# A change to a kernel

A Trainium2 kernel in raw Bass for eight cores. Each change is traced through the code before it is run; then its result is given, and at the end why.

## The inputs

From the reference program:

~~~python
D_MODEL = 1024
BATCH = 16
SEQ = 2048
DEPTH = 2
N_MIXERS = 2
N_HGRN_LAYERS = (DEPTH + N_MIXERS - 1) // N_MIXERS
N_CONV_LAYERS = DEPTH // N_MIXERS
MEM_LEN = 256
HGRN_HEADS = 8
HGRN_DIM = D_MODEL // HGRN_HEADS
HGRN_CHUNK = 64
CONV_WIDTH = 31
XATTN_HEADS = 4
XATTN_DIM = D_MODEL // XATTN_HEADS
D_FF = 2816
RMS_EPS = 1e-6
LN_EPS = 1e-5
kernel_name = "hgrn2_conformer_conv_interleaved_macaron_memxattn"
def setup_inputs(seed: int = 0) -> dict:
    key = jax.random.key(seed)
    ks = iter(jax.random.split(key, 40))
    D, F, L = D_MODEL, D_FF, DEPTH
    nA, nB = N_HGRN_LAYERS, N_CONV_LAYERS
    def w(shape, fan_in):
        return jax.random.normal(next(ks), shape, jnp.float32) * (fan_in ** -0.5)
    def gain(shape):
        return 1.0 + 0.02 * jax.random.normal(next(ks), shape, jnp.float32)
    def bias(shape):
        return 0.02 * jax.random.normal(next(ks), shape, jnp.float32)
    return {
        "x": jax.random.normal(next(ks), (BATCH, SEQ, D), jnp.float32),
        "mem": jax.random.normal(next(ks), (BATCH, MEM_LEN, D), jnp.float32),
        "ffn1_norm": gain((L, D)),
        "ffn1_w_in": w((L, D, 2 * F), D),
        "ffn1_w_out": w((L, F, D), F),
        "mix_norm": gain((L, D)),
        "hgrn_w_in": w((nA, D, 4 * D), D),
        "hgrn_head_norm": gain((nA, D)),
        "hgrn_w_out": w((nA, D, D), D),
        "hgrn_lb_logits": 0.1 * jax.random.normal(next(ks), (nA + 1, D), jnp.float32),
        "conv_w_in": w((nB, D, 2 * D), D),
        "conv_b_in": bias((nB, 2 * D)),
        "conv_dw": w((nB, CONV_WIDTH, D), CONV_WIDTH),
        "conv_dw_b": bias((nB, D)),
        "conv_ln_g": gain((nB, D)),
        "conv_ln_b": bias((nB, D)),
        "conv_w_out": w((nB, D, D), D),
        "conv_b_out": bias((nB, D)),
        "xattn_norm": gain((L, D)),
        "xattn_wq": w((L, D, D), D),
        "xattn_wkv": w((L, D, 2 * D), D),
        "xattn_wo": w((L, D, D), D),
        "ffn2_norm": gain((L, D)),
        "ffn2_w_in": w((L, D, 2 * F), D),
        "ffn2_w_out": w((L, F, D), F),
        "mem_norm": gain((D,)),
        "final_norm": gain((D,)),
    }
~~~

## The kernel

This version passes the check below. Parts that the changes do not touch are left out, as marked.

~~~python
import math
import numpy as np
import concourse.bass as bass
import concourse.mybir as mybir
from concourse.bass_utils import run_bass_kernel_spmd
F32 = mybir.dt.float32
BF16 = mybir.dt.bfloat16
AF = mybir.ActivationFunctionType
ALU = mybir.AluOpType
D = 1024
KC = 8
FF = 2816
FC = 22
MEM = 256
CW = 31
PAD = 32
N_CORES = 8
RMS_EPS = 1e-6
# ... lines 19 to 33 left out
class Meter:
# ... lines 35 to 43 left out
    def transpose(self, out, in_, identity):
        k = 4.0 if in_.dtype == F32 else 1.0
        self._set(max(60.0, k * in_.shape[0] * 0.4167 + 8), 230.0)
    def activation(self, out, in_, func, bias=0.0, scale=1.0, accum_out=None):
        p = sum(0.0 if type(a) in (int, float) else 93.0 for a in (bias, scale))
        q = 0.0 if accum_out is None else 190.0
        self._set(90 + p + q + 0.833 * cols(in_), 180.0, TABLES.get(func, 0))
    def _dve(self, n, rate, fixed=160.0):
        self._set(fixed + n * rate, 90.0)
    def tensor_tensor(self, out, in0, in1, op):
        self._dve(cols(out), 0.52 if narrow(out, in0, in1) else 1.04)
    def scalar_tensor_tensor(self, out, in0, scalar, in1, op0, op1):
        self._dve(cols(out), 1.04, 120.0 if cols(out) <= 128 else 160.0)
    def tensor_scalar(self, out, in0, scalar1, scalar2, op0, op1=None):
        two = 0.5 if onchip(out, in0) else 1.0
        self._dve(cols(out), 1.04 * two * (0.5 if narrow(out, in0) else 1.0))
    def tensor_copy(self, out, in_):
        two = 0.5 if onchip(out, in_) else 1.0
        self._dve(cols(out), 1.04 * two * (0.5 if narrow(out, in_) else 1.0))
    def reciprocal(self, out, in_):
        self._dve(cols(out), 6.25)
# ... lines 65 to 72 left out
    def dma_start(self, out, in_, allow_slow_non_contiguous=False):
        n = out.shape[0] * cols(out)
        self._set(60.0, 2000.0 + n * 4 / 230.0)
# ... lines 76 to 108 left out
class Prog:
# ... lines 110 to 114 left out
        self.place = []
        self.meter = Meter()
    def bank(self, pin=False):
        self.groups.append([])
        self.place.append(0)
        return len(self.groups) - 1
    def unpin(self, b):
        pass
    def op(self, eng, fn, reads=(), writes=(), dma=False):
        idx = len(self.ops)
        deps = set()
        for k in reads:
            w = self.last_w.get(k)
            if w is not None:
                deps.add(w)
        for k in writes:
            w = self.last_w.get(k)
            if w is not None:
                deps.add(w)
            deps.update(self.readers.get(k, ()))
        for k in reads:
            self.readers.setdefault(k, []).append(idx)
        opens = -1
        for k in writes:
            self.last_w[k] = idx
            self.readers[k] = []
        for k in set(reads) | set(writes):
            if k[0] == "ps":
                if not self.groups[k[1]]:
                    opens = k[1]
                self.groups[k[1]].append(idx)
        deps.discard(idx)
        m = self.meter
        fn(m)
        busy, late = m.busy, m.late
        if dma and eng == "pool":
            busy = 900.0
        elif eng == "pool":
            busy *= 2.0
        self.ops.append(dict(eng=eng, fn=fn, deps=deps, dma=dma, signal=False, busy=busy, late=late, table=m.table, opens=opens))
        return idx
# ... lines 156 to 159 left out
        after = [[] for _ in range(n)]
# ... lines 161 to 264 left out
    def emit(self, sems, dma_sems):
# ... lines 266 to 277 left out
        for e in ENGS:
            for o in per_eng[e]:
                if o["dma"]:
# ... lines 281 to 284 left out
                    o["sem"] = ("dma", s)
                    o["val"] = slot_cnt[s]
                elif o["signal"]:
                    cnt[e] += 1
                    o["sem"] = ("eng", e)
                    o["val"] = cnt[e]
        def semobj(s):
            return dma_sems[s[1]] if s[0] == "dma" else sems[s[1]]
        def run(eng_name, eng):
            waited = {}
            for o in per_eng[eng_name]:
                need = {}
                for d in o["deps"]:
                    p = ops[d]
                    if p["eng"] == "pe" and eng_name == "pe" and not p["dma"] and not o["dma"]:
# ... lines 300 to 303 left out
                if o["dma"] and o["prev"] > 0:
# ... lines 305 to 307 left out
                for s, v in sorted(need.items()):
                    if waited.get(s, 0) >= v:
                        continue
                    eng.wait_ge(semobj(s), v)
                    waited[s] = v
                ins = o["fn"](eng)
                if o["dma"]:
# ... lines 315 to 317 left out
            for o in per_eng[eng_name]:
                if o["dma"]:
                    s = o["sem"]
                    if waited.get(s, 0) < o["val"]:
                        eng.wait_ge(semobj(s), o["val"])
                        waited[s] = o["val"]
        return run
class ABuf:
    def __init__(self, arena, off_bytes, n, dtype):
        esz = 4 if dtype == F32 else 2
        assert off_bytes % 4 == 0
        nb = n * esz
        assert nb % 4 == 0
        self.off = off_bytes
        self.esz = esz
        self.n = n
        a = arena[:, off_bytes // 4:(off_bytes + nb) // 4]
        self.ap = a if dtype == F32 else a.bitcast(BF16)
        assert tuple(self.ap.shape) == (128, n), (self.ap.shape, n)
    def keys(self, lo=0, hi=None):
        hi = self.n if hi is None else hi
        b0 = self.off + lo * self.esz
        b1 = self.off + hi * self.esz
        return [("pg", i) for i in range(b0 // PG, (b1 - 1) // PG + 1)]
class Carver:
    def __init__(self, arena, nbytes):
        self.arena = arena
# ... lines 345 to 349 left out
    def take(self, n, dtype):
        esz = 4 if dtype == F32 else 2
        nb = (n * esz + PG - 1) // PG * PG
        assert self.off + nb <= self.nbytes, ("arena overflow", self.off, nb, self.nbytes)
        b = ABuf(self.arena, self.off, n, dtype)
        self.off += nb
        return b
def build(T=2048, NSEQ=2, stages=None, dump=None):
    NT = T // 128
    NB = T // 512
    ALL = ["ffn1_0", "mix_0", "xattn_0", "ffn2_0", "ffn1_1", "mix_1", "xattn_1", "ffn2_1", "final"]
    stages = ALL if stages is None else stages
# ... lines 362 to 364 left out
    x_d = din("x", [NSEQ, T, D])
    mem_d = din("mem", [NSEQ, MEM, D])
    ffn_norm_d = [din("ffn1_norm", [2, D]), din("ffn2_norm", [2, D])]
# ... lines 368 to 371 left out
    hg_hn_d = din("hgrn_head_norm", [1, D])
    hg_wout_d = din("hgrn_w_out", [1, D, D])
    hg_lb_d = din("hgrn_lb_logits", [2, D])
    cv_win_d = din("conv_w_in", [1, D, 2 * D])
    cv_bin_d = din("conv_b_in", [1, 2 * D])
    cv_dw_d = din("conv_dw", [1, CW, D])
    cv_dwb_d = din("conv_dw_b", [1, D])
    cv_lng_d = din("conv_ln_g", [1, D])
    cv_lnb_d = din("conv_ln_b", [1, D])
# ... lines 381 to 386 left out
    mem_norm_d = din("mem_norm", [D])
    fin_norm_d = din("final_norm", [D])
    y_d = nc.dram_tensor("y", [NSEQ, T, D], F32, kind="ExternalOutput").ap()
    dbg_d = nc.dram_tensor("dbg", [128, 8, 512], F32, kind="ExternalOutput").ap() if dump is not None else None
    HNT_B = KC * T * 2
    ARENA_B = HNT_B + 87 * 1024
    from contextlib import ExitStack
    es = ExitStack()
    with es:
        def sb(name, shape, dt):
            return es.enter_context(nc.sbuf_tensor(name, list(shape), dt))
        h = sb("h", [128, NT, D], F32)
        arena = sb("arena", [128, ARENA_B // 4], F32)
        gB = sb("gB", [128, 2, D], F32)
        hn_tok = sb("hn_tok", [128, 2, D], BF16)
        junk = sb("junk", [128, D], BF16)
        ident = sb("ident", [128, 128], BF16)
        identf = sb("identf", [128, 128], F32)
# ... lines 405 to 408 left out
        stat = sb("stat", [128, 3, 32], F32)
        vecs = sb("vecs", [128, 16, 8], F32)
        dwT = sb("dwT", [128, KC, CW], F32)
        memnT = sb("memnT", [128, KC, MEM], BF16)
        eg = sb("eg", [128, 3, 4], F32)
        ps = es.enter_context(nc.psum_tensor("ps", [128, 8, 512], F32))
# ... lines 415 to 417 left out
        P = Prog()
        CV = Carver(arena, ARENA_B)
        CV.base = HNT_B
        hnT_buf = ABuf(arena, 0, KC * T, BF16)
        hnT = hnT_buf.ap.rearrange("p (c t) -> p c t", t=T)
        memt_buf = ABuf(arena, ARENA_B - 8192, 2 * D, F32)
        memt = memt_buf.ap.rearrange("p (t d) -> p t d", d=D)
        dwtok_buf = ABuf(arena, ARENA_B - 8192 - 4096, D, F32)
        dwtok = dwtok_buf.ap[0:CW, :]
        V_LB, V_OML, V_NOML, V_HN, V_BA, V_BG, V_DWB, V_LNG, V_LNB, V_L0, V_L1, V_BT, V_NH, V_LC = range(14)
        def psk(b):
            return [("ps", b)]
        def psb(b):
# ... lines 431 to 439 stand in the diff
        P.op("pool", lambda e: e.memset(onesf[:], 1.0), writes=["onesf"])
        P.op("pool", lambda e: e.tensor_copy(out=ones[:], in_=onesf[:]), reads=["onesf"], writes=["ones"])
        P.op("pool", lambda e: e.affine_select(out=onesf[:], in_=onesf[:], pattern=[[1, 128]], compare_op=ALU.is_ge, fill=0.0, base=0, channel_multiplier=-1), reads=["onesf"], writes=["onesf"])
        P.op("pool", lambda e: e.tensor_copy(out=maskT[:], in_=onesf[:]), reads=["onesf"], writes=["maskT"])
        P.op("pool", lambda e: e.memset(rmask[:], 1.0), writes=["rmask"])
# ... lines 445 to 472 stand in the diff
            P.op("act", lambda e: e.activation(out=stat[:, 1, 0:n], in_=stat[:, 0, 0:n], func=AF.Sqrt, bias=RMS_EPS, scale=1.0 / D), reads=[("ss", c) for c in range(n)], writes=["sd"])
            P.op("dve", lambda e: e.reciprocal(out=stat[:, 2, 0:n], in_=stat[:, 1, 0:n]), reads=["sd"], writes=["rstd"])
        def begin_norm(gain_src):
            g = gslot[0] % 2
            gslot[0] += 1
            load_gain(g, gain_src)
            return g
        def block_rstd(blk):
            c0 = blk * 4
            for tt in range(c0, c0 + 4):
                norm_stats(h[:, tt, :], tt, [("h", tt)])
            P.op("act", lambda e: e.activation(out=stat[:, 1, c0:c0 + 4], in_=stat[:, 0, c0:c0 + 4], func=AF.Sqrt, bias=RMS_EPS, scale=1.0 / D), reads=[("ss", c) for c in range(c0, c0 + 4)], writes=[("sd", blk)])
            P.op("dve", lambda e: e.reciprocal(out=stat[:, 2, c0:c0 + 4], in_=stat[:, 1, c0:c0 + 4]), reads=[("sd", blk)], writes=[("rstd", blk)])
        def norm_block(blk, g, skip_rstd=False):
            if not skip_rstd:
                block_rstd(blk)
            for tt in range(blk * 4, blk * 4 + 4):
                s = tt % 2
                P.op("dve", lambda e, tt=tt, s=s: e.scalar_tensor_tensor(out=hn_tok[:, s, :], in0=h[:, tt, :], scalar=stat[:, 2, tt:tt + 1], in1=gB[:, g, :], op0=ALU.mult, op1=ALU.mult),
                     reads=[("h", tt), ("rstd", blk), ("gB", g)], writes=[("hn_tok", s)])
                b = P.bank()
                for c in range(KC):
                    P.op("pe", lambda e, c=c, s=s, b=b: e.transpose(out=psb16(b)[:, c * 128:(c + 1) * 128], in_=hn_tok[:, s, c * 128:(c + 1) * 128], identity=ident[:]),
                         reads=[("hn_tok", s), "ident"], writes=psk(b))
                eng = "act" if tt % 2 == 0 else "dve"
                if eng == "act":
                    fn = lambda e, tt=tt, b=b: e.activation(out=hnT[:, :, tt * 128:(tt + 1) * 128], in_=psb16(b).rearrange("p (c t) -> p c t", t=128), func=AF.Copy)
# ... lines 500 to 515 stand in the diff
            return hk_cache[blk]
        hk_cache = {}
        def wload(dst_ap, src_ap, wkeys):
            P.op("pool", lambda e: e.dma_start(out=dst_ap, in_=src_ap), writes=wkeys, dma=True)
# ... lines 520 to 526 stand in the diff
            NS = 3
            wi = [CV.take(KC * 512, BF16) for _ in range(NS)]
            wo = [CV.take(2 * D, BF16) for _ in range(NS)]
            sg = [CV.take(512, BF16) for _ in range(2)]
            act = [CV.take(2 * 512, BF16) for _ in range(3)]
            NG = FC // 2
            def load_group(g):
                s = g % NS
                wiv = wi[s].ap.rearrange("p (a k n) -> p a k n", a=2, n=256)
                f0 = g * 256
# ... lines 537 to 544 stand in the diff
                s = g % NS
                wiv = wi[s].ap.rearrange("p (a k n) -> p a k n", a=2, n=256)
                actv = act[a].ap.rearrange("p (j n) -> p j n", n=512)
                for j in range(2):
                    bg = P.bank()
                    bu = P.bank()
                    for (bb, ga) in ((bg, 0), (bu, 1)):
                        for k in range(KC):
                            P.op("pe", lambda e, bb=bb, ga=ga, k=k, j=j: e.matmul(psb(bb), lhsT=wiv[:, ga, k, j * 128:(j + 1) * 128], rhs=hnT[:, k, blk * 512:(blk + 1) * 512], start=(k == 0), stop=(k == KC - 1)),
                                 reads=wi[s].keys(ga * KC * 256, (ga + 1) * KC * 256) + hnT_keys(blk), writes=psk(bb))
                    P.op("act", lambda e, bg=bg, j=j: e.activation(out=sg[j].ap, in_=psb(bg), func=AF.Silu), reads=psk(bg), writes=sg[j].keys())
                    P.op("dve", lambda e, bu=bu, j=j: e.tensor_tensor(out=actv[:, j, :], in0=psb(bu), in1=sg[j].ap, op=ALU.mult),
                         reads=psk(bu) + sg[j].keys(), writes=act[a].keys(j * 512, (j + 1) * 512))
            def outproj(g, blk, a):
                s = g % NS
                wov = wo[s].ap.rearrange("p (j n) -> p j n", n=D)
                actv = act[a].ap.rearrange("p (j n) -> p j n", n=512)
                for t4 in range(4):
                    tt = blk * 4 + t4
                    for half in range(2):
                        bo = P.bank()
                        for j in range(2):
                            P.op("pe", lambda e, bo=bo, j=j, t4=t4, half=half: e.matmul(psb(bo), lhsT=actv[:, j, t4 * 128:(t4 + 1) * 128], rhs=wov[:, j, half * 512:(half + 1) * 512], start=(j == 0), stop=(j == 1)),
# ... lines 568 to 585 stand in the diff
            wq_d = xa_wq_d[layer]
            wkv_d = xa_wkv_d[layer]
            wo_d = xa_wo_d[layer]
            CV.reset()
            wq = CV.take(KC * D, BF16)
            wo = CV.take(KC * D, BF16)
            wkv = [CV.take(KC * 512, BF16) for _ in range(2)]
            kT = CV.take(KC * MEM, BF16)
            vsb = CV.take(2 * D, BF16)
# ... lines 595 to 610 left out
            for i in range(4):
                wv = wkv[i % 2].ap.rearrange("p (k n) -> p k n", n=512)
                if i < 2:
                    for c4 in range(4):
                        b = P.bank()
                        for k in range(KC):
                            P.op("pe", lambda e, b=b, k=k, c4=c4, wv=wv: e.matmul(ps[:, P.place[b], 0:MEM], lhsT=wv[:, k, c4 * 128:(c4 + 1) * 128], rhs=memnT[:, k, :], start=(k == 0), stop=(k == KC - 1)),
                                 reads=wkv[i % 2].keys() + ["memnT"], writes=psk(b))
                        P.op("act", lambda e, b=b, c=i * 4 + c4: e.activation(out=kTv[:, c, :], in_=ps[:, P.place[b], 0:MEM], func=AF.Copy, scale=float(256 ** -0.5)), reads=psk(b), writes=kT.keys())
                else:
                    for mt in range(2):
                        b = P.bank()
                        for k in range(KC):
                            P.op("pe", lambda e, b=b, k=k, mt=mt, wv=wv: e.matmul(psb(b), lhsT=memnT[:, k, mt * 128:(mt + 1) * 128], rhs=wv[:, k, :], start=(k == 0), stop=(k == KC - 1)),
                                 reads=wkv[i % 2].keys() + ["memnT"], writes=psk(b))
                        P.op("dve", lambda e, b=b, mt=mt, i=i: e.tensor_copy(out=vv[:, mt, (i - 2) * 512:(i - 1) * 512], in_=psb(b)), reads=psk(b), writes=vsb.keys())
# ... lines 627 to 631 left out
            def qproj(blk):
                for c in range(KC):
                    b = P.bank()
# ... lines 635 to 641 left out
            def woproj(blk):
                for t4 in range(4):
                    tt = blk * 4 + t4
                    for half in range(2):
                        b = P.bank()
# ... lines 647 to 649 left out
                        add_to_h(tt, half, b)
            pend_hook = [None]
            qproj(0)
            for blk in range(NB):
                def scores(hh, xs):
                    ev = expT[xs].ap.rearrange("p (t n) -> p t n", n=512)
                    for mt in range(2):
                        b = P.bank()
                        for j in range(2):
                            c = 2 * hh + j
                            P.op("pe", lambda e, b=b, j=j, c=c, mt=mt: e.matmul(psb(b), lhsT=kTv[:, c, mt * 128:(mt + 1) * 128], rhs=qTv[:, c, :], start=(j == 0), stop=(j == 1)),
                                 reads=kT.keys() + qT.keys(c * 512, (c + 1) * 512), writes=psk(b))
                        P.op("act", lambda e, b=b, mt=mt, ev=ev: e.activation(out=ev[:, mt, :], in_=psb(b), func=AF.Exp), reads=psk(b), writes=expT[xs].keys(mt * 512, (mt + 1) * 512))
                def attend(hh, xs):
                    ev = expT[xs].ap.rearrange("p (t n) -> p t n", n=512)
                    bd = P.bank()
                    for mt in range(2):
                        P.op("pe", lambda e, bd=bd, mt=mt, ev=ev: e.matmul(psb(bd), lhsT=ones[:], rhs=ev[:, mt, :], start=(mt == 0), stop=(mt == 1)),
                             reads=expT[xs].keys() + ["ones"], writes=psk(bd))
                    P.op("dve", lambda e, bd=bd, xs=xs: e.reciprocal(out=rB[xs].ap, in_=psb(bd)), reads=psk(bd), writes=rB[xs].keys())
                    for j in range(2):
                        c = 2 * hh + j
                        b = P.bank()
                        for mt in range(2):
                            P.op("pe", lambda e, b=b, c=c, mt=mt, ev=ev: e.matmul(psb(b), lhsT=vv[:, mt, c * 128:(c + 1) * 128], rhs=ev[:, mt, :], start=(mt == 0), stop=(mt == 1)),
                                 reads=vsb.keys() + expT[xs].keys(), writes=psk(b))
                        P.op("dve", lambda e, b=b, c=c, xs=xs: e.tensor_tensor(out=oTv[:, c, :], in0=psb(b), in1=rB[xs].ap, op=ALU.mult), reads=psk(b) + rB[xs].keys(), writes=oT.keys(c * 512, (c + 1) * 512))
# ... lines 677 to 681 left out
                if blk + 1 < NB:
                    qproj(blk + 1)
                if pend_hook[0] is not None:
                    hook(pend_hook[0])
                    pend_hook[0] = None
                woproj(blk)
                if hasattr(hook, "pre"):
                    hook.pre(blk)
                pend_hook[0] = blk
            hook(pend_hook[0])
        def emit_conv(hook):
# ... lines 693 to 700 left out
            dg = [CV.take(CW * 128, BF16) for _ in range(2)]
            u2b = [CV.take(512, BF16) for _ in range(2)]
            sq = [CV.take(512, BF16) for _ in range(2)]
            nrm = [CV.take(512, F32) for _ in range(2)]
            CH = Carver(arena, HNT_B) if HNT_B >= 31 * 1024 else CV
# ... lines 706 to 715 left out
            g = gslot[0] % 2
            gslot[0] += 1
            load_gain(g, cv_bout_d[0])
            def bout_add(tt):
                P.op("pool", lambda e: e.tensor_tensor(out=h[:, tt, :], in0=h[:, tt, :], in1=gB[:, g, :], op=ALU.add), reads=[("h", tt), ("gB", g)], writes=[("h", tt)])
# ... lines 721 to 750 left out
            def conv_outproj(blk):
                for t4 in range(4):
                    tt = blk * 4 + t4
# ... lines 754 to 825 left out
        def emit_hgrn(hook):
# ... lines 827 to 855 left out
            def proj(i):
                hd, blk = units[i]
# ... lines 858 to 860 left out
                def grp(a):
                    bb = P.bank()
# ... lines 863 to 867 left out
                P.op("act", lambda e: e.activation(out=A[t].ap, in_=psb(bf), func=AF.Tanh, scale=-0.5), reads=psk(bf), writes=A[t].keys())
# ... lines 869 to 873 left out
                P.op("act", lambda e: e.activation(out=Bf[t].ap, in_=A[t].ap, func=AF.Ln, scale=vecs[:, V_NH, hd:hd + 1], bias=vecs[:, V_BT, hd:hd + 1]), reads=A[t].keys() + [("vec", V_NH), ("vec", V_BT)], writes=Bf[t].keys())
                P.op("dve", lambda e: e.tensor_tensor_scan(out=Cf[t].ap, data0=rmask[:], data1=Bf[t].ap, initial=0.0, op0=ALU.mult, op1=ALU.add), reads=Bf[t].keys() + ["rmask"], writes=Cf[t].keys())
                P.op("act", lambda e: e.activation(out=Bf[t].ap, in_=Cf[t].ap, func=AF.Exp), reads=Cf[t].keys(), writes=Bf[t].keys())
                P.op("act", lambda e: e.activation(out=Cf[t].ap, in_=Cf[t].ap, func=AF.Exp, scale=-1.0, bias=vecs[:, V_LC, hd:hd + 1]), reads=Cf[t].keys() + [("vec", V_LC)], writes=Cf[t].keys())
                P.op("dve", lambda e: e.scalar_tensor_tensor(out=kg[t].ap, in0=A[t].ap, scalar=1.0, in1=Cf[t].ap, op0=ALU.add, op1=ALU.mult), reads=A[t].keys() + Cf[t].keys(), writes=kg[t].keys())
                P.op("pool", lambda e: e.tensor_tensor(out=qg[u].ap, in0=SQ[t].ap, in1=Bf[t].ap, op=ALU.mult), reads=SQ[t].keys() + Bf[t].keys(), writes=qg[u].keys())
                P.op("pool", lambda e: e.tensor_copy(out=eg[:, u, :], in_=quad(Bf[t])[:, :, 127]), reads=Bf[t].keys(), writes=[("eg", u)])
                yield
                bv = P.bank()
                for t4 in range(4):
                    for k in range(KC):
                        P.op("pe", lambda e, t4=t4, k=k: e.matmul(ps[:, P.place[bv], t4 * 128:(t4 + 1) * 128], lhsT=hnT[:, k, blk * 512 + t4 * 128:blk * 512 + (t4 + 1) * 128], rhs=v[:, 2, k, :], start=(k == 0), stop=(k == KC - 1)),
# ... lines 886 to 888 left out
            def rec(i):
                hd, blk = units[i]
# ... lines 891 to 893 left out
                bsc = P.bank()
                for c in range(4):
                    cs = slice(c * 128, (c + 1) * 128)
                    P.op("pe", lambda e, cs=cs: e.matmul(ps[:, P.place[bsc], cs], lhsT=kg[t].ap[:, cs], rhs=qg[u].ap[:, cs], start=True, stop=True), reads=kg[t].keys() + qg[u].keys(), writes=psk(bsc))
                bkt = P.bank()
                for c in range(4):
                    cs = slice(c * 128, (c + 1) * 128)
                    P.op("pe", lambda e, cs=cs: e.transpose(out=psb16(bkt)[:, cs], in_=kg[t].ap[:, cs], identity=ident[:]), reads=kg[t].keys() + ["ident"], writes=psk(bkt))
                P.op("dve", lambda e: e.tensor_copy(out=kgt[t].ap, in_=psb16(bkt)[:, 0:512]), reads=psk(bkt), writes=kgt[t].keys())
                P.op("dve", lambda e: e.tensor_tensor(out=scTv, in0=ps[:, P.place[bsc], :].rearrange("p (t n) -> p t n", n=128), in1=maskT[:, None, :].to_broadcast([128, 4, 128]), op=ALU.mult), reads=psk(bsc) + ["maskT"], writes=scT[t].keys())
                yield
                bds = P.bank()
                for c in range(4):
                    cs = slice(c * 128, (c + 1) * 128)
                    P.op("pe", lambda e, c=c, cs=cs: e.matmul(ps[:, P.place[bds], cs], lhsT=kgtv[:, c, :], rhs=vtv[:, c, :], start=True, stop=True), reads=kgt[t].keys() + vt[u].keys(), writes=psk(bds))
                for c in range(4):
                    cs = slice(c * 128, (c + 1) * 128)
                    if c == 0 and blk == 0:
                        P.op("dve", lambda e, cs=cs: e.tensor_copy(out=Uv[:, 0, :], in_=ps[:, P.place[bds], cs]), reads=psk(bds), writes=U[t].keys(0, 128))
# ... lines 913 to 917 left out
                    P.op("dve", lambda e, c=c, cs=cs, prev=prev, sc=sc: e.scalar_tensor_tensor(out=Uv[:, c, :], in0=prev, scalar=sc, in1=ps[:, P.place[bds], cs], op0=ALU.mult, op1=ALU.add),
                         reads=prevk + [sck] + psk(bds), writes=U[t].keys(c * 128, (c + 1) * 128))
                P.op("pool", lambda e: e.tensor_tensor(out=Sbv, in0=Uv, in1=eg[:, u, :, None].to_broadcast([128, 4, 128]), op=ALU.mult), reads=U[t].keys() + [("eg", u)], writes=Sb[t].keys())
                yield
                bo = P.bank()
                for c in range(4):
                    cs = slice(c * 128, (c + 1) * 128)
                    first = c == 0 and blk == 0
                    P.op("pe", lambda e, c=c, cs=cs, first=first: e.matmul(ps[:, P.place[bo], cs], lhsT=vtv[:, c, :], rhs=scTv[:, c, :], start=True, stop=first), reads=vt[u].keys() + scT[t].keys(), writes=psk(bo))
                    if first:
                        continue
                    pb, pbk = (quad(Sb[pt])[:, 3, :], Sb[pt].keys(384, 512)) if c == 0 else (Sbv[:, c - 1, :], Sb[t].keys((c - 1) * 128, c * 128))
                    P.op("pe", lambda e, cs=cs, pb=pb: e.matmul(ps[:, P.place[bo], cs], lhsT=pb, rhs=qg[u].ap[:, cs], start=False, stop=True), reads=pbk + qg[u].keys(), writes=psk(bo))
                P.op("act", lambda e: e.activation(out=sqo[t].ap, in_=psb(bo), func=AF.Square), reads=psk(bo), writes=sqo[t].keys())
                yield
                bs = P.bank()
                P.op("pe", lambda e: e.matmul(psb(bs), lhsT=ones[:], rhs=sqo[t].ap, start=True, stop=True), reads=sqo[t].keys() + ["ones"], writes=psk(bs))
                P.op("act", lambda e: e.activation(out=rs[t].ap, in_=psb(bs), func=AF.Ln, bias=RMS_EPS, scale=1.0 / 128), reads=psk(bs), writes=rs[t].keys())
                P.op("act", lambda e: e.activation(out=rs[t].ap, in_=rs[t].ap, func=AF.Exp, scale=-0.5), reads=rs[t].keys(), writes=rs[t].keys())
                P.op("pool", lambda e: e.tensor_tensor(out=rs[t].ap, in0=rs[t].ap, in1=gs[u].ap, op=ALU.mult), reads=rs[t].keys() + gs[u].keys(), writes=rs[t].keys())
                dst = ogT[hd % GH][blk]
                P.op("dve", lambda e: e.scalar_tensor_tensor(out=dst.ap, in0=psb(bo), scalar=vecs[:, V_HN, hd:hd + 1], in1=rs[t].ap, op0=ALU.mult, op1=ALU.mult), reads=psk(bo) + rs[t].keys() + [("vec", V_HN)], writes=dst.keys())
                yield
            def outp(i):
                hd, blk = units[i]
                if hd % GH != GH - 1:
                    return
                for t4 in range(4):
                    tt = blk * 4 + t4
                    for half in range(2):
                        b = P.bank()
# ... lines 949 to 952 left out
                        add_to_h(tt, half, b)
                    if t4 % 2:
                        yield
                if hd == KC - 1:
                    hook(blk)
            units = [(hd, blk) for hd in range(KC) for blk in range(NB)]
            n = len(units)
            load_head(0)
            def step(gen):
                if gen is not None:
                    next(gen, None)
            def drain(gen):
                if gen is not None:
                    for _ in gen:
                        pass
            for i in range(n + 2):
# ... lines 969 to 976 left out
                step(gr)
                step(go)
                step(gp)
                drain(gr)
                drain(go)
                drain(gp)
                if i < n and units[i][1] == 0 and units[i][0] + 1 < KC:
                    load_head(units[i][0] + 1)
# ... lines 985 to 1012 stand in the diff
                    seq_stages.append((xa_norm_d[layer], lambda hook, layer=layer: emit_xattn(layer, hook)))
                if "ffn2_%d" % layer in stages:
                    seq_stages.append((ffn_norm_d[1][layer], lambda hook, layer=layer: emit_ffn(1, layer, hook)))
            has_final = "final" in stages
# ... lines 1017 to 1025 stand in the diff
                    inner = lambda blk: final_block(blk, gf, sq_i)
                else:
# ... lines 1028 to 1035 stand in the diff
                for blk in range(NB):
                    hk(blk)
            else:
                g0 = begin_norm(seq_stages[0][0])
                for blk in range(NB):
                    norm_block(blk, g0)
                for i, (gsrc, emit_fn) in enumerate(seq_stages):
                    if i + 1 < len(seq_stages):
                        gn = begin_norm(seq_stages[i + 1][0])
                        pre_done = set()
                        def hk(blk, gn=gn, pre_done=pre_done):
                            norm_block(blk, gn, skip_rstd=(blk in pre_done))
                        def hk_pre(blk, pre_done=pre_done):
                            block_rstd(blk)
                            pre_done.add(blk)
                        hk.pre = hk_pre
                    else:
                        hk = tail_hook_factory()
# ... lines 1054 to 1056 left out
        def _(e):
            run("sp", e)
# ... lines 1059 to 1075 left out
def kernel(**inputs):
    arrs = {k: np.ascontiguousarray(np.asarray(inputs[k], dtype=np.float32)) for k in _IN_NAMES}
    B, T, _ = arrs["x"].shape
    nseq = B // N_CORES
    nc = build(T=T, NSEQ=nseq)
    in_maps = []
    for c in range(N_CORES):
# ... lines 1083 to 1085 left out
        in_maps.append(m)
    res = run_bass_kernel_spmd(nc, in_maps, core_ids=list(range(N_CORES)))
    return np.concatenate([r["y"] for r in res.results], axis=0).astype(np.float32)
~~~

## The check

Each version is built for the chip and then run in the instruction-level simulator with its race detector on. The run must end, and the outputs must be finite and agree with the reference within bounds. A version can fail by a data race, a semaphore race, a deadlock, NaN or inf, wrong values, a read of memory that it has not written, or a refusal by the build. The simulator fills memory that was never written with NaN and refuses most reads of bytes that still belong to an earlier tile.

## Change 1, to the kernel above

~~~diff
--- before.py
+++ after.py
@@ -431,9 +431,10 @@
             return ps[:, P.place[b], :]
         def psb16(b):
             return ps[:, P.place[b], :].bitcast(BF16)
-        for blk in range(NB):
-            P.op("sp", lambda e, blk=blk: e.dma_start(out=h[:, blk * 4:(blk + 1) * 4, :], in_=x_d[0, blk * 512:(blk + 1) * 512, :].rearrange("(t p) d -> p t d", p=128)),
-                 writes=[("h", blk * 4 + i) for i in range(4)], dma=True)
+        def load_x_tile(sq, tt, eng="sp"):
+            P.op(eng, lambda e: e.dma_start(out=h[:, tt, :], in_=x_d[sq, tt * 128:(tt + 1) * 128, :]), writes=[("h", tt)], dma=True)
+        for tt in range(4):
+            load_x_tile(0, tt)
         P.op("pool", lambda e: e.memset(identf[:], 0.0), writes=["identf"])
         P.op("pool", lambda e: e.affine_select(out=identf[:], in_=identf[:], pattern=[[-1, 128]], compare_op=ALU.not_equal, fill=1.0, base=0, channel_multiplier=1), reads=["identf"], writes=["identf"])
         P.op("pool", lambda e: e.tensor_copy(out=ident[:], in_=identf[:]), reads=["identf"], writes=["ident"])
@@ -445,28 +446,30 @@
         P.op("pool", lambda e: e.memset(rmask[:].rearrange("p (c t) -> p c t", t=128)[:, :, 0:1], 0.0), reads=["rmask"], writes=["rmask"])
         def load_vec(slot, src):
             P.op("sp", lambda e: e.dma_start(out=vecs[:, slot, :], in_=src.rearrange("(c p) -> p c", p=128), allow_slow_non_contiguous=True), writes=[("vec", slot)], dma=True)
-        load_vec(V_L0, hg_lb_d[0])
-        load_vec(V_L1, hg_lb_d[1])
-        load_vec(V_HN, hg_hn_d[0])
-        load_vec(V_BA, cv_bin_d[0, 0:D])
-        load_vec(V_BG, cv_bin_d[0, D:2 * D])
-        load_vec(V_DWB, cv_dwb_d[0])
-        load_vec(V_LNG, cv_lng_d[0])
-        load_vec(V_LNB, cv_lnb_d[0])
-        P.op("dve", lambda e: e.tensor_tensor(out=vecs[:, V_LB, :], in0=vecs[:, V_L0, :], in1=vecs[:, V_L1, :], op=ALU.subtract), reads=[("vec", V_L0), ("vec", V_L1)], writes=[("vec", V_LB)])
-        P.op("act", lambda e: e.activation(out=vecs[:, V_LB, :], in_=vecs[:, V_LB, :], func=AF.Sigmoid), reads=[("vec", V_LB)], writes=[("vec", V_LB)])
-        P.op("dve", lambda e: e.tensor_scalar(out=vecs[:, V_OML, :], in0=vecs[:, V_LB, :], scalar1=-1.0, scalar2=1.0, op0=ALU.mult, op1=ALU.add), reads=[("vec", V_LB)], writes=[("vec", V_OML)])
-        P.op("dve", lambda e: e.tensor_scalar(out=vecs[:, V_NH, :], in0=vecs[:, V_OML, :], scalar1=-0.5, scalar2=None, op0=ALU.mult), reads=[("vec", V_OML)], writes=[("vec", V_NH)])
-        P.op("dve", lambda e: e.tensor_tensor(out=vecs[:, V_BT, :], in0=vecs[:, V_LB, :], in1=vecs[:, V_NH, :], op=ALU.subtract), reads=[("vec", V_LB), ("vec", V_NH)], writes=[("vec", V_BT)])
-        P.op("act", lambda e: e.activation(out=vecs[:, V_LC, :], in_=vecs[:, V_OML, :], func=AF.Ln, scale=0.5), reads=[("vec", V_OML)], writes=[("vec", V_LC)])
-        P.op("sp", lambda e: e.dma_start(out=dwtok[:], in_=cv_dw_d[0]), writes=dwtok_buf.keys(), dma=True)
-        b0 = P.bank()
-        for c in range(KC):
-            P.op("pe", lambda e, c=c: e.transpose(out=ps[:, P.place[b0], c * 32:c * 32 + CW], in_=dwtok[:, c * 128:(c + 1) * 128], identity=identf[0:CW, 0:CW]), reads=dwtok_buf.keys() + ["identf"], writes=psk(b0))
-        P.op("dve", lambda e: e.tensor_copy(out=dwT[:], in_=ps[:, P.place[b0], 0:256].rearrange("p (c j) -> p c j", j=32)[:, :, 0:CW]), reads=psk(b0), writes=["dwT"])
+        def load_vectors():
+            load_vec(V_L0, hg_lb_d[0])
+            load_vec(V_L1, hg_lb_d[1])
+            load_vec(V_HN, hg_hn_d[0])
+            load_vec(V_BA, cv_bin_d[0, 0:D])
+            load_vec(V_BG, cv_bin_d[0, D:2 * D])
+            load_vec(V_DWB, cv_dwb_d[0])
+            load_vec(V_LNG, cv_lng_d[0])
+            load_vec(V_LNB, cv_lnb_d[0])
+            P.op("dve", lambda e: e.tensor_tensor(out=vecs[:, V_LB, :], in0=vecs[:, V_L0, :], in1=vecs[:, V_L1, :], op=ALU.subtract), reads=[("vec", V_L0), ("vec", V_L1)], writes=[("vec", V_LB)])
+            P.op("act", lambda e: e.activation(out=vecs[:, V_LB, :], in_=vecs[:, V_LB, :], func=AF.Sigmoid), reads=[("vec", V_LB)], writes=[("vec", V_LB)])
+            P.op("dve", lambda e: e.tensor_scalar(out=vecs[:, V_OML, :], in0=vecs[:, V_LB, :], scalar1=-1.0, scalar2=1.0, op0=ALU.mult, op1=ALU.add), reads=[("vec", V_LB)], writes=[("vec", V_OML)])
+            P.op("dve", lambda e: e.tensor_scalar(out=vecs[:, V_NH, :], in0=vecs[:, V_OML, :], scalar1=-0.5, scalar2=None, op0=ALU.mult), reads=[("vec", V_OML)], writes=[("vec", V_NH)])
+            P.op("dve", lambda e: e.tensor_tensor(out=vecs[:, V_BT, :], in0=vecs[:, V_LB, :], in1=vecs[:, V_NH, :], op=ALU.subtract), reads=[("vec", V_LB), ("vec", V_NH)], writes=[("vec", V_BT)])
+            P.op("act", lambda e: e.activation(out=vecs[:, V_LC, :], in_=vecs[:, V_OML, :], func=AF.Ln, scale=0.5), reads=[("vec", V_OML)], writes=[("vec", V_LC)])
+            P.op("sp", lambda e: e.dma_start(out=dwtok[:], in_=cv_dw_d[0]), writes=dwtok_buf.keys(), dma=True)
+            b0 = P.bank()
+            for c in range(KC):
+                P.op("pe", lambda e, c=c: e.transpose(out=ps[:, P.place[b0], c * 32:c * 32 + CW], in_=dwtok[:, c * 128:(c + 1) * 128], identity=identf[0:CW, 0:CW]), reads=dwtok_buf.keys() + ["identf"], writes=psk(b0))
+            P.op("dve", lambda e: e.tensor_copy(out=dwT[:], in_=ps[:, P.place[b0], 0:256].rearrange("p (c j) -> p c j", j=32)[:, :, 0:CW]), reads=psk(b0), writes=["dwT"])
         def load_gain(slot, src):
             P.op("sp", lambda e: e.dma_start(out=gB[:, slot, :], in_=src.partition_broadcast(128)), writes=[("gB", slot)], dma=True)
         gslot = [0]
+        started = []
         def norm_stats(src_tile_ap, col, rkeys):
             P.op("act", lambda e: e.activation(out=junk[:], in_=src_tile_ap, func=AF.Square, accum_out=stat[:, 0, col:col + 1]), reads=rkeys, writes=[("ss", col), "junk"])
         def norm_rstd(n):
@@ -500,16 +503,20 @@
                 else:
                     fn = lambda e, tt=tt, b=b: e.tensor_copy(out=hnT[:, :, tt * 128:(tt + 1) * 128], in_=psb16(b).rearrange("p (c t) -> p c t", t=128))
                 P.op(eng, fn, reads=psk(b), writes=[k for c in range(KC) for k in hnT_buf.keys(c * T + tt * 128, c * T + (tt + 1) * 128)])
-        fin_stage = [ABuf(arena, ARENA_B - 16384 + i * 4096, D, F32) for i in range(2)]
+        fin_stage = [ABuf(arena, ARENA_B - 16384 + i * 4096, D, F32) for i in range(4)]
         fin_i = [0]
         def final_block(blk, g, sq_i):
-            block_rstd(blk)
             for tt in range(blk * 4, blk * 4 + 4):
-                fs = fin_stage[fin_i[0] % 2]
+                fs = fin_stage[fin_i[0] % 4]
                 fin_i[0] += 1
+                norm_stats(h[:, tt, :], tt, [("h", tt)])
+                P.op("act", lambda e, tt=tt: e.activation(out=stat[:, 1, tt:tt + 1], in_=stat[:, 0, tt:tt + 1], func=AF.Sqrt, bias=RMS_EPS, scale=1.0 / D), reads=[("ss", tt)], writes=[("sdt", tt), ("sd", blk)])
+                P.op("dve", lambda e, tt=tt: e.reciprocal(out=stat[:, 2, tt:tt + 1], in_=stat[:, 1, tt:tt + 1]), reads=[("sdt", tt), ("sd", blk)], writes=[("rt", tt), ("rstd", blk)])
                 P.op("dve", lambda e, tt=tt, fs=fs: e.scalar_tensor_tensor(out=fs.ap, in0=h[:, tt, :], scalar=stat[:, 2, tt:tt + 1], in1=gB[:, g, :], op0=ALU.mult, op1=ALU.mult),
-                     reads=[("h", tt), ("rstd", blk), ("gB", g)], writes=fs.keys())
+                     reads=[("h", tt), ("rt", tt), ("rstd", blk), ("gB", g)], writes=fs.keys())
                 P.op("sp", lambda e, tt=tt, fs=fs: e.dma_start(out=y_d[sq_i, tt * 128:(tt + 1) * 128, :], in_=fs.ap), reads=fs.keys(), writes=[("y", sq_i, tt)], dma=True)
+                if sq_i + 1 < NSEQ:
+                    load_x_tile(sq_i + 1, tt)
         def hnT_keys(blk):
             if blk not in hk_cache:
                 hk_cache[blk] = [k for c in range(KC) for k in hnT_buf.keys(c * T + blk * 512, c * T + (blk + 1) * 512)]
@@ -520,7 +527,7 @@
         def add_to_h(tt, half, b):
             P.op("dve", lambda e: e.tensor_tensor(out=h[:, tt, half * 512:(half + 1) * 512], in0=psb(b), in1=h[:, tt, half * 512:(half + 1) * 512], op=ALU.add),
                  reads=psk(b) + [("h", tt)], writes=[("h", tt)])
-        def emit_ffn(which, layer, hook):
+        def emit_ffn(which, layer, hook, middle=None):
             win = ffn_win_d[which][layer]
             wout = ffn_wout_d[which][layer]
             CV.reset()
@@ -537,8 +544,13 @@
                 wload(wiv[:, 0], win[:, f0:f0 + 256].rearrange("(k p) n -> p k n", p=128), wi[s].keys(0, KC * 256))
                 wload(wiv[:, 1], win[:, FF + f0:FF + f0 + 256].rearrange("(k p) n -> p k n", p=128), wi[s].keys(KC * 256, 2 * KC * 256))
                 wload(wo[s].ap.rearrange("p (j n) -> p j n", n=D), wout[f0:f0 + 256, :].rearrange("(j p) n -> p j n", p=128), wo[s].keys())
+            first = which == 0 and layer == 0 and not started
             load_group(0)
+            if first:
+                for tt in range(4, NT):
+                    load_x_tile(0, tt, "pool")
             load_group(1)
+            started.append(1)
             ai = [0]
             pending = [None]
             def gateup(g, blk, a):
@@ -568,18 +580,22 @@
                                  reads=act[a].keys() + wo[s].keys(), writes=psk(bo))
                         P.op("dve", lambda e, bo=bo, tt=tt, half=half: e.scalar_tensor_tensor(out=h[:, tt, half * 512:(half + 1) * 512], in0=psb(bo), scalar=0.5, in1=h[:, tt, half * 512:(half + 1) * 512], op0=ALU.mult, op1=ALU.add),
                              reads=psk(bo) + [("h", tt)], writes=[("h", tt)])
-            for g in range(NG):
-                for blk in range(NB):
-                    a = ai[0] % 3
-                    ai[0] += 1
-                    gateup(g, blk, a)
-                    if pending[0] is not None:
-                        outproj(*pending[0])
-                        if pending[0][0] == NG - 1:
-                            hook(pending[0][1])
-                    pending[0] = (g, blk, a)
-                    if blk == 0 and g + 2 < NG:
-                        load_group(g + 2)
+            TAIL = 2
+            units = [(g, blk) for g in range(NG - TAIL) for blk in range(NB)]
+            units += [(g, blk) for blk in range(NB) for g in range(NG - TAIL, NG)]
+            for i, (g, blk) in enumerate(units):
+                a = ai[0] % 3
+                ai[0] += 1
+                gateup(g, blk, a)
+                if pending[0] is not None:
+                    outproj(*pending[0])
+                    if pending[0][0] == NG - 1:
+                        hook(pending[0][1])
+                pending[0] = (g, blk, a)
+                if blk == 0 and g + 2 < NG and g < NG - TAIL:
+                    load_group(g + 2)
+                if middle is not None and i == 5 * NB:
+                    middle()
             outproj(*pending[0])
             hook(pending[0][1])
         def emit_xattn(layer, hook):
@@ -985,28 +1001,31 @@
                 if i < n and units[i][1] == 0:
                     load_out(units[i][0])
         for sq_i in range(NSEQ):
-            if any(st.startswith("xattn") for st in stages):
-                g = gslot[0] % 2
-                gslot[0] += 1
-                load_gain(g, mem_norm_d)
-                P.op("sp", lambda e, sq_i=sq_i: e.dma_start(out=memt[:], in_=mem_d[sq_i].rearrange("(t p) d -> p t d", p=128)), writes=memt_buf.keys(), dma=True)
-                for mt in range(2):
-                    norm_stats(memt[:, mt, :], 16 + mt, memt_buf.keys())
-                P.op("act", lambda e: e.activation(out=stat[:, 1, 16:18], in_=stat[:, 0, 16:18], func=AF.Sqrt, bias=RMS_EPS, scale=1.0 / D), reads=[("ss", 16), ("ss", 17)], writes=[("sd", "m")])
-                P.op("dve", lambda e: e.reciprocal(out=stat[:, 2, 16:18], in_=stat[:, 1, 16:18]), reads=[("sd", "m")], writes=[("rstd", "m")])
-                for mt in range(2):
-                    s = mt % 2
-                    P.op("dve", lambda e, mt=mt, s=s, g=g: e.scalar_tensor_tensor(out=hn_tok[:, s, :], in0=memt[:, mt, :], scalar=stat[:, 2, 16 + mt:17 + mt], in1=gB[:, g, :], op0=ALU.mult, op1=ALU.mult),
-                         reads=memt_buf.keys() + [("rstd", "m"), ("gB", g)], writes=[("hn_tok", s)])
-                    b = P.bank()
-                    for c in range(KC):
-                        P.op("pe", lambda e, c=c, s=s, b=b: e.transpose(out=psb16(b)[:, c * 128:(c + 1) * 128], in_=hn_tok[:, s, c * 128:(c + 1) * 128], identity=ident[:]),
-                             reads=[("hn_tok", s), "ident"], writes=psk(b))
-                    P.op("dve", lambda e, mt=mt, b=b: e.tensor_copy(out=memnT[:, :, mt * 128:(mt + 1) * 128], in_=psb16(b).rearrange("p (c t) -> p c t", t=128)), reads=psk(b), writes=["memnT"])
+            def middle(sq_i=sq_i):
+                if sq_i == 0:
+                    load_vectors()
+                if any(st.startswith("xattn") for st in stages):
+                    g = gslot[0] % 2
+                    gslot[0] += 1
+                    load_gain(g, mem_norm_d)
+                    P.op("sp", lambda e, sq_i=sq_i: e.dma_start(out=memt[:], in_=mem_d[sq_i].rearrange("(t p) d -> p t d", p=128)), writes=memt_buf.keys(), dma=True)
+                    for mt in range(2):
+                        norm_stats(memt[:, mt, :], 16 + mt, memt_buf.keys())
+                    P.op("act", lambda e: e.activation(out=stat[:, 1, 16:18], in_=stat[:, 0, 16:18], func=AF.Sqrt, bias=RMS_EPS, scale=1.0 / D), reads=[("ss", 16), ("ss", 17)], writes=[("sd", "m")])
+                    P.op("dve", lambda e: e.reciprocal(out=stat[:, 2, 16:18], in_=stat[:, 1, 16:18]), reads=[("sd", "m")], writes=[("rstd", "m")])
+                    for mt in range(2):
+                        s = mt % 2
+                        P.op("dve", lambda e, mt=mt, s=s, g=g: e.scalar_tensor_tensor(out=hn_tok[:, s, :], in0=memt[:, mt, :], scalar=stat[:, 2, 16 + mt:17 + mt], in1=gB[:, g, :], op0=ALU.mult, op1=ALU.mult),
+                             reads=memt_buf.keys() + [("rstd", "m"), ("gB", g)], writes=[("hn_tok", s)])
+                        b = P.bank()
+                        for c in range(KC):
+                            P.op("pe", lambda e, c=c, s=s, b=b: e.transpose(out=psb16(b)[:, c * 128:(c + 1) * 128], in_=hn_tok[:, s, c * 128:(c + 1) * 128], identity=ident[:]),
+                                 reads=[("hn_tok", s), "ident"], writes=psk(b))
+                        P.op("dve", lambda e, mt=mt, b=b: e.tensor_copy(out=memnT[:, :, mt * 128:(mt + 1) * 128], in_=psb16(b).rearrange("p (c t) -> p c t", t=128)), reads=psk(b), writes=["memnT"])
             seq_stages = []
             for layer in range(2):
                 if "ffn1_%d" % layer in stages:
-                    seq_stages.append((ffn_norm_d[0][layer], lambda hook, layer=layer: emit_ffn(0, layer, hook)))
+                    seq_stages.append((ffn_norm_d[0][layer], lambda hook, layer=layer: emit_ffn(0, layer, hook, middle if layer == 0 else None)))
                 if "mix_%d" % layer in stages:
                     seq_stages.append((mix_norm_d[layer], (lambda hook: emit_hgrn(hook)) if layer == 0 else (lambda hook: emit_conv(hook))))
                 if "xattn_%d" % layer in stages:
@@ -1017,9 +1036,6 @@
             def store_block(blk, sq_i=sq_i):
                 for tt in range(blk * 4, blk * 4 + 4):
                     P.op("sp", lambda e, tt=tt: e.dma_start(out=y_d[sq_i, tt * 128:(tt + 1) * 128, :], in_=h[:, tt, :]), reads=[("h", tt)], writes=[("y", sq_i, tt)], dma=True)
-            def load_x_block(sq, blk):
-                P.op("sp", lambda e: e.dma_start(out=h[:, blk * 4:(blk + 1) * 4, :], in_=x_d[sq, blk * 512:(blk + 1) * 512, :].rearrange("(t p) d -> p t d", p=128)),
-                     writes=[("h", blk * 4 + i) for i in range(4)], dma=True)
             def tail_hook_factory(sq_i=sq_i):
                 if has_final:
                     gf = begin_norm(fin_norm_d)
@@ -1028,8 +1044,6 @@
                     inner = store_block
                 def tail(blk):
                     inner(blk)
-                    if sq_i + 1 < NSEQ:
-                        load_x_block(sq_i + 1, blk)
                 return tail
             if not seq_stages:
                 hk = tail_hook_factory()
~~~

### Trace

1. The hunks in order.
   - Hunk 1: the four 512-row loads of `x` into `h` become `load_x_tile`, called for tiles 0 to 3 on sp.
   - Hunk 2: the vector loads, their arithmetic and the `dwT` transposes move into `load_vectors()`. `started` is new.
   - Hunk 3: `fin_stage` grows from 2 to 4 buffers. `final_block` computes its statistics per tile and issues the next sequence's tile load.
   - Hunk 4: `emit_ffn` gains `middle`.
   - Hunk 5: on the first FFN, tiles 4 to NT-1 are loaded from pool after `load_group(0)`.
   - Hunk 6: the unit order gets a block-major tail of two groups, and `middle()` runs at `i == 5 * NB`.
   - Hunk 7: the memory norm moves into `middle`, which is passed to the first FFN.
   - Hunks 8 and 9: `load_x_block` and its call in `tail` are gone.

2. Sizes: T=2048, so NT=16, NB=4 and NG=11. Each core gets 16/8 = 2 sequences. After hunk 1 the recorded writers of `("h", tt)` are the sp loads for tt 0 to 3. Tiles 4 to 15 get `load_x_tile(0, tt, "pool")` inside `emit_ffn`. The question is whether any reader of those tiles is recorded earlier.

3. The driver for a sequence with stages is printed and no hunk alters it: `g0 = begin_norm(seq_stages[0][0])`, then `for blk in range(NB): norm_block(blk, g0)`, and only then the loop that calls each `emit_fn`. By hand for sq_i=0:
   - `norm_block(0)` reads tiles 0 to 3, whose last writers are the sp loads.
   - `norm_block(1)` calls `block_rstd(1)`, which calls `norm_stats(h[:, 4, :], 4, [("h", 4)])`. At that moment `self.last_w.get(("h", 4))` is None, so `if w is not None` adds no dependency.
   - The same holds for tiles 5 to 7, for block 2 (8 to 11) and for block 3 (12 to 15).

4. Could a later load still run first? In `P.op` a write adds `deps.update(self.readers.get(k, ()))`. The pool load of tile 4 is recorded after the Square activation and after the `scalar_tensor_tensor` that reads `h[:, 4, :]`. Both are in `readers[("h", 4)]`, so the load depends on both. The scheduler's lines are left out, but `emit` turns these deps into waits, and a schedule that respects them puts the load after the norm. The pool queue therefore waits for exactly the reads that needed its data. It is no deadlock, since those reads do not wait for the load, and no race, since both sides are ordered.

5. The consequence: `h` is a raw `sbuf_tensor`, and no printed line writes tiles 4 to 15 before this point. The bytes hold the simulator's NaN fill. The activation `func=AF.Square, accum_out=stat[:, 0, 4:5]` gives NaN in `junk` and in the statistic. Sqrt and reciprocal keep it. `hn_tok` becomes NaN, and its transposes carry it through PSUM into `hnT` columns 512 to 2047. `gateup(0, 1, a)` multiplies those columns, and `outproj` adds NaN to `h`. Although `x` has then arrived in tiles 4 to 15, the FFN contribution is already NaN, so `y` cannot recover. This holds on every schedule.

6. Could the stage list avoid it? `stages = ALL` by default and `kernel` calls `build(T=T, NSEQ=nseq)`, so `seq_stages` is non-empty and its first entry is `ffn1_0`. With T=512 there would be no tile 4, but the inputs give 2048.

7. The FFN order. The main units are g=0..8 over four blocks, then (9,0),(10,0),(9,1),(10,1) and so on. The last loads come at (8,0): `load_group(10)` into slot 10 % 3 = 1, last used by group 7. `outproj(7, 3)` was recorded before it, in the same trip. Group 9 went to slot 0 at (7,0), after `outproj(6, 3)`. The guard `g < NG - TAIL` stops further loads. Groups 9 and 10 stay in slots 0 and 1 through the tail.

8. The hook in the tail. After (10,0) the pending entry is flushed on the trip of (9,1), following `gateup(9, 1)`. `hook(0)` then rewrites `hnT` block 0, whose last reader is `gateup(10, 0)`. The final trip (10,3) is flushed after the loop. `act` rotates over three buffers with one pending, and page keys order the reuse.

9. `middle` in the arena. The FFN takes 3×8192 + 3×4096 + 2×1024 + 3×2048 = 45056 bytes above `HNT_B`. The arena has 87×1024 = 89088 there. `dwtok` begins at 89088-12288 = 76800 and `memt` at 80896, both above the carve. `fin_stage` spans the last 16384 bytes exactly, and its four buffers share page keys with `memt`, so sequence 1's `memt` load waits for the stores' reads.

10. Gain slots. For sequence 0, ffn1 takes slot 0 and mix takes slot 1 before `emit_fn`. `middle` takes slot 0, after the ffn1 norm was recorded. The xattn gain takes slot 1 after the mix hooks were recorded. The key `("gB", g)` orders each.

11. Vectors. `load_vectors()` runs at i=20 of the first FFN. Their readers in `emit_hgrn` and `emit_conv` are recorded later, so `("vec", ...)` and `"dwT"` have writers by then. `identf` is written at the start, before those transposes. `memnT` is written in the same call, ahead of the first xattn.

12. `final_block`. Per tile, the Sqrt writes `("sdt", tt)` and `("sd", blk)`, the reciprocal reads both, and the scaled product reads `("rt", tt)`. The tile load for sequence 1 writes `("h", tt)` after the product's read, which is in `readers`. The store reads `fs`, not `h`. For sequence 1 every tile has this writer before its `norm_block`, so the missing-writer fault belongs to sequence 0 only.

13. Weighing. The certain fault is the one in steps 3 to 5: 12 of 16 tiles of `h` are normalised before any load of them is recorded, and the reader dependency forces the loads to come last. The root is a read of never-written SBUF. Those bytes are not another tile's, and they are filled with NaN, so the forecast is that it shows as NaN from the first Square on tile 4 onward, with an unwritten-memory report as the nearest alternative. Nothing in steps 7 to 12 fails earlier.

Verdict before the run: it produces NaN or inf (chance of passing: 3 in 100).

### Result

The version read memory that it had not written, or went out of bounds.

~~~text
RuntimeError: Attempt to read data for sbuf tensor h (id: 6) accessed memory that's uninitialized
~~~

## Trying a fix

Steps 3 to 5 found this: tensor `h` in the message is the one whose tiles 4 to 15 are normalised before their pool loads are recorded. The repair must record those norms after those loads, keeping `load_group(0)` first; stage lists without `ffn1_0` also lose loads and vectors.

~~~diff
--- before.py
+++ after.py
@@ -434,5 +434,5 @@
         def load_x_tile(sq, tt, eng="sp"):
             P.op(eng, lambda e: e.dma_start(out=h[:, tt, :], in_=x_d[sq, tt * 128:(tt + 1) * 128, :]), writes=[("h", tt)], dma=True)
-        for tt in range(4):
+        for tt in range(4 if "ffn1_0" in stages else NT):
             load_x_tile(0, tt)
         P.op("pool", lambda e: e.memset(identf[:], 0.0), writes=["identf"])
@@ -471,4 +471,5 @@
         gslot = [0]
         started = []
+        late = []
         def norm_stats(src_tile_ap, col, rkeys):
             P.op("act", lambda e: e.activation(out=junk[:], in_=src_tile_ap, func=AF.Square, accum_out=stat[:, 0, col:col + 1]), reads=rkeys, writes=[("ss", col), "junk"])
@@ -550,4 +551,6 @@
                 for tt in range(4, NT):
                     load_x_tile(0, tt, "pool")
+                for lb, lg in late:
+                    norm_block(lb, lg)
             load_group(1)
             started.append(1)
@@ -1023,4 +1026,6 @@
                                  reads=[("hn_tok", s), "ident"], writes=psk(b))
                         P.op("dve", lambda e, mt=mt, b=b: e.tensor_copy(out=memnT[:, :, mt * 128:(mt + 1) * 128], in_=psb16(b).rearrange("p (c t) -> p c t", t=128)), reads=psk(b), writes=["memnT"])
+            if "ffn1_0" not in stages:
+                middle()
             seq_stages = []
             for layer in range(2):
@@ -1053,5 +1058,8 @@
                 g0 = begin_norm(seq_stages[0][0])
                 for blk in range(NB):
-                    norm_block(blk, g0)
+                    if sq_i == 0 and blk > 0 and "ffn1_0" in stages:
+                        late.append((blk, g0))
+                    else:
+                        norm_block(blk, g0)
                 for i, (gsrc, emit_fn) in enumerate(seq_stages):
                     if i + 1 < len(seq_stages):
~~~

Blocks 1 to 3 of sequence 0 are now normalised after the twelve pool loads and before the first `gateup`, so `("h", tt)` has a writer and `hnT` is ready. The loads wait for no norm, so no cycle arises. Gain slot 0 is still intact, since `middle` refills it later. No bank or arena space is added. The remaining risk is a second fault in the moved memory norm, the tail order or the left-out scheduler. Chance of passing: 88 in 100.

The patched version passed the check.

The pass confirms the cause, and the patch cures the fault: the norms of blocks 1 to 3 are recorded after the twelve pool loads; the patched version was not run on a chip. It gives up no part of the change. The lines for lists without `ffn1_0` were not exercised. One place is left: without `final`, `store_block` never calls `load_x_tile(sq_i + 1, tt)`, so sequence 1 would start from old `h`.

## Why change 1 failed

The rule comes from the code's own dependency tracking: a read is ordered only behind writers already recorded, so every load must be recorded before the first reader of its tile. A chip would be harmed too (not run): the code orders the norm of 12 tiles before their `x` arrives, so it would use whatever the SBUF held. Before the change the four up-front block loads protected these lines.

The trace in hindsight. The cause was found, but the predicted outcome was wrong: the trace expected NaN and named the unwritten-memory report only as the alternative. Steps 3 and 4 decided it.

Step 5, "gives NaN in `junk` and in the statistic", is false for this run: the simulator refused the read. Step 13, "it shows as NaN from the first Square", is false likewise.

Step 9, "its four buffers share page keys with `memt`", is false by bytes: above `HNT_B` the buffers start at 72704, 76800, 80896 and 84992, and `memt` at 80896, so only the last two overlap it; the second overlaps `dwtok`.

Step 4 relied on left-out scheduler lines. The patched version keeps the tail order, `middle` and `final_block` and passed, which supports what steps 7 to 12 conclude about them for the default stages.

To carry over. When up-front loads are moved into a later stage function, find the first recorded reader of every tile and check that its load is recorded before it. A tracker that gives a read a dependency only where a last writer exists, and makes a write depend on the earlier readers, orders a late load after the read, and reports nothing.
